# A change to a kernel

A Trainium2 kernel in Tile. Each change is traced through the code before it is run; then its result is given, and at the end why.

## The inputs

From the reference program:

~~~python
D_MODEL = 1024
BATCH = 1
SEQ = 1024
DEPTH = 1
N_MIXERS = 2
EPS = 1e-6
GLA_HEADS = 4
GLA_DK = D_MODEL // 2 // GLA_HEADS
GLA_DV = D_MODEL // GLA_HEADS
GLA_GATE_RANK = 16
GLA_GATE_TAU = 16.0
GLA_CHUNK = 64
GLA_IN = 2 * GLA_HEADS * GLA_DK + GLA_HEADS * GLA_DV + GLA_GATE_RANK + GLA_HEADS * GLA_DV
MLA_HEADS = 8
MLA_NOPE = 128
MLA_ROPE = 64
MLA_V = D_MODEL // MLA_HEADS
MLA_Q_LORA = D_MODEL // 4
MLA_KV_LORA = D_MODEL // 8
MLA_IN = MLA_Q_LORA + MLA_KV_LORA + MLA_ROPE
MLA_SCALE = (MLA_NOPE + MLA_ROPE) ** -0.5
ROPE_THETA = 10000.0
Q_BLOCK = 128
MOE_GROUPS = 8
MOE_PER_GROUP = 8
MOE_EXPERTS = MOE_GROUPS * MOE_PER_GROUP
MOE_TOPK = 2
MOE_FF = D_MODEL // 4
MOE_BLOCK = 128
CHUNK = 64
D_MIX = D_MODEL
SSD_WIDTH = D_MIX // 2
ATTN_WIDTH = D_MIX - SSD_WIDTH
SSD_HEAD_DIM = 64
SSD_HEADS = SSD_WIDTH // SSD_HEAD_DIM
SSD_GROUPS = 2
SSD_HPG = SSD_HEADS // SSD_GROUPS
SSD_STATE = 128
SSD_CONV = 4
SSD_CHUNK = CHUNK
ATTN_HEAD_DIM = 64
LEFT_CHUNKS = 8
def setup_inputs(seed=0):
    out = dict(first_inputs(seed))
    for name, value in second_inputs(seed + 1).items():
        if name != "x":
            out[name + "_2"] = value
    return out
def setup_inputs(seed=0):
    import zlib
    import numpy as np
    out = dict(_drawn_inputs(seed))
    spreads = {}
    factors = {'norm_mix_w_2': 2.916,
     'ssd_conv_b_2': 8.0,
     'd_skip_2': 23.2,
     'ssd_norm_w_2': 3.731,
     'rel_bias_2': 3.55,
     'norm_ffn_w_2': 2.987}
    for name, (base, spread) in spreads.items():
        noise = np.random.default_rng([zlib.crc32(name.encode()), seed]).standard_normal(out[name].shape)
        drawn = base * np.exp(spread * noise) if base else spread * noise
        out[name] = __import__('jax').numpy.asarray(drawn.astype(out[name].dtype))
    for name, factor in factors.items():
        out[name] = (out[name] * factor).astype(out[name].dtype)
    return out
~~~

## The kernel

This version passes the check below. Parts that the changes do not touch are left out, as marked.

~~~python
import itertools
from contextlib import ExitStack
import concourse.bass as bass
import concourse.tile as tile
from concourse import mybir
from concourse._compat import with_exitstack
F32 = mybir.dt.float32
F32R = mybir.dt.float32r
BF16 = mybir.dt.bfloat16
I32 = mybir.dt.int32
U32 = mybir.dt.uint32
ACT = mybir.ActivationFunctionType
# ... lines 13 to 19 left out
D = 1024
NT = 8
def bcast_rows(ap, n, parts=128):
    return bass.AP(tensor=ap.tensor, offset=ap.offset, ap=[[0, parts], [1, n]])
def interleave(main, *others):
    acc = [0.0] * len(others)
    live = [True] * len(others)
    for _ in main:
        for i, (g, rate) in enumerate(others):
            acc[i] += rate
            while live[i] and acc[i] >= 1.0:
# ... lines 31 to 33 left out
                except StopIteration:
                    live[i] = False
    for i, (g, _) in enumerate(others):
        if live[i]:
# ... lines 38 to 43 left out
    def __init__(self, pool, bufs=1):
        self.pool, self.bufs, self.n = pool, bufs, {}
    def tile(self, shape, dt, name, tag=None, bufs=None):
        tag = tag or name
        b = bufs or self.bufs
        i = self.n.get(tag, 0)
        self.n[tag] = i + 1
        return self.pool.tile(shape, dt, name=name, tag=f"{tag}_{i % b}", bufs=1)
# ... lines 52 to 64 left out
    def tile(self):
        i = self.n % self.N
        self.n += 1
        p = self.ps[i - 1] if i else self.p0
        return (p.tile([128, 8, 512], F32, name="w13", tag=f"w13_{i}", bufs=1),
                p.tile([128, 2, D], F32, name="w2", tag=f"w2_{i}", bufs=1))
# ... lines 71 to 105 left out
def phase_gla(k, x, attn_norm, w_in, w_gate, b_gate, out_norm, w_o, ffn_norm, w_group, w_expert,
# ... lines 107 to 112 left out
    with top:
# ... lines 114 to 149 left out
        def load_x(t):
            xt = hd.tile([128, D], F32, name="xt", tag=("tE", "tL", "qT")[t % 3])
            nc.sync.dma_start(out=xt, in_=x[t * 128:(t + 1) * 128, :])
            return xt
# ... lines 154 to 355 left out
            on = hd.tile([128, 256], F32, name="on", tag="on", bufs=2)
# ... lines 357 to 436 left out
        for i, _ in enumerate(pipeline(tile_in, NT)):
# ... lines 438 to 442 left out
        def mod_step(every):
            if next(ticks) % every == 0:
# ... lines 445 to 449 left out
        rest = pipeline(lambda t: core(0, t), NT, 3)
        for h in range(1, 4):
# ... lines 452 to 462 left out
            rest = pipeline(lambda t, h=h: core(h, t), NT, 4)
# ... lines 464 to 722 left out
        V.tensor_scalar(out=self.keep["slot"][:, t0:t1, :], in0=sl, scalar1=64.0 * 64.0, scalar2=None, op0=ALU.min)
# ... lines 724 to 747 left out
        slot=k.const.tile([128, NT, 2], I32, name="slot"), xrow=c.tile([128, 32], I32, name="xrow"))
# ... lines 749 to 758 left out
def phase_moe(k, h2_d, x1_d, yd, keep, slots, load_13, load_2, w0):
    tc, nc = k.tc, k.nc
    with ExitStack() as ctx:
# ... lines 762 to 853 left out
        with tc.If(most > CAP), ExitStack() as over:
            ov = Ring(over.enter_context(tc.tile_pool(name="m_ov", bufs=1)), 1)
            V = nc.vector
            blk = ov.tile([128, 64], F32, name="oblk")
            V.tensor_scalar(out=blk, in0=keep["cnt"], scalar1=-float(CAP), scalar2=0.0, op0=ALU.add, op1=ALU.max)
            bi = ov.tile([128, 64], I32, name="obi")
            V.tensor_scalar(out=bi, in0=blk, scalar1=63.0, scalar2=None, op0=ALU.add)
            V.tensor_single_scalar(out=bi, in_=bi, scalar=6, op=ALU.logical_shift_right)
            V.tensor_copy(blk, bi)
            one = ov.tile([128, 64], F32, name="oone")
            V.memset(one, 1.0)
            cum = ov.tile([128, 64], F32, name="ocum")
            V.tensor_tensor_scan(out=cum, data0=one, data1=blk, initial=0.0, op0=ALU.mult, op1=ALU.add)
            base = one
            V.tensor_tensor(out=base, in0=cum, in1=blk, op=ALU.subtract)
            i32 = ov.tile([128, 32], F32, name="oi32")
            nc.gpsimd.iota(i32, pattern=[[1, 32]], base=0, channel_multiplier=0, allow_small_or_imprecise_dtypes=True)
            j64 = sp.tile([128, 4, 64], F32, name="oj64", tag="hid", bufs=1)
            eb = ov.tile([128, 32], F32, name="oeb")
            for j in range(0, 32, 4):
                V.tensor_tensor(out=j64, in0=cum.unsqueeze(1).to_broadcast([128, 4, 64]),
                                in1=i32[:, j:j + 4].unsqueeze(2).to_broadcast([128, 4, 64]), op=ALU.is_le)
                V.tensor_reduce(out=eb[:, j:j + 4], in_=j64, axis=AX.X, op=ALU.add)
            ebi = ov.tile([128, 32], I32, name="oebi")
            V.tensor_scalar(out=ebi, in0=eb, scalar1=63.0, scalar2=None, op0=ALU.min)
            i128 = ov.tile([128, 128], F32, name="oi128")
            nc.gpsimd.iota(i128, pattern=[[1, 128]], base=0, channel_multiplier=0, allow_small_or_imprecise_dtypes=True)
            tok = ov.tile([128, NT], F32, name="otok")
            nc.gpsimd.iota(tok, pattern=[[128, NT]], base=1, channel_multiplier=1,
                           allow_small_or_imprecise_dtypes=True)
            tbl = pyp.tile([128, 512], F32, name="otbl", tag="mpy")[:, 0:32]
            sl = ov.tile([128, NT], F32, name="osl")
            ok = ov.tile([128, NT], F32, name="ook")
            si = ov.tile([128, 2, NT], I32, name="osi")
            lo = ov.tile([128, NT], F32, name="olo")
            hi = ov.tile([128, NT], F32, name="ohi")
            for c in range(2):
                pos = keep["pos"][:, :, c]
                for j in range(0, NT, 4):
                    V.tensor_tensor(out=j64, in0=keep["E"][:, j:j + 4, c, :],
                                    in1=base.unsqueeze(1).to_broadcast([128, 4, 64]), op=ALU.mult)
                    V.tensor_reduce(out=sl[:, j:j + 4], in_=j64, axis=AX.X, op=ALU.add)
                V.scalar_tensor_tensor(out=sl, in0=sl, scalar=64.0, in1=pos, op0=ALU.mult, op1=ALU.add)
                V.tensor_scalar(out=ok, in0=pos, scalar1=CAP - 0.5, scalar2=None, op0=ALU.is_gt)
                V.scalar_tensor_tensor(out=sl, in0=sl, scalar=-float(CAP), in1=ok, op0=ALU.add, op1=ALU.mult)
                V.tensor_copy(si[:, 0, :], sl)
                V.tensor_single_scalar(out=si[:, 1, :], in_=si[:, 0, :], scalar=7, op=ALU.logical_shift_right)
                V.tensor_single_scalar(out=si[:, 0, :], in_=si[:, 0, :], scalar=127, op=ALU.bitwise_and)
                V.tensor_copy(lo, si[:, 0, :])
                V.tensor_copy(hi, si[:, 1, :])
                for t in range(NT):
                    oh = sp.tile([128, 256], F32, name="ooh", tag="sg", bufs=1)[:, 0:128]
                    V.tensor_scalar(out=oh, in0=i128, scalar1=lo[:, t:t + 1], scalar2=None, op0=ALU.is_equal)
                    rhs = ov.tile([128, 32], F32, name="orhs")
                    V.tensor_scalar(out=rhs[:, 0:16], in0=i32[:, 0:16], scalar1=hi[:, t:t + 1],
                                    scalar2=ok[:, t:t + 1], op0=ALU.is_equal, op1=ALU.mult)
                    V.tensor_scalar(out=rhs[:, 16:32], in0=rhs[:, 0:16], scalar1=keep["gates"][:, t, c:c + 1],
                                    scalar2=None, op0=ALU.mult)
                    V.tensor_scalar(out=rhs[:, 0:16], in0=rhs[:, 0:16], scalar1=tok[:, t:t + 1], scalar2=None,
                                    op0=ALU.mult)
                    nc.tensor.matmul(tbl, oh, rhs, start=(c == 0 and t == 0), stop=(c == 1 and t == NT - 1))
            ox = ov.tile([128, 16], I32, name="oxrow")
            og = ov.tile([128, 16], F32, name="ogate")
            slot_rows(nc, ov, tbl, 16, ox, og)
            oc = ov.tile([128, 1], I32, name="oc")
            half = ov.tile([128, 2], I32, name="ohalf")
            V.memset(half, 0)
            V.memset(half[64:128, 0:1], 65536)
            V.memset(half[0:64, 1:2], 65536)
            for j in range(16):
                es = [nc.sync.value_load(ebi[0:1, 2 * j + i:2 * j + i + 1], min_val=0, max_val=63) for i in range(2)]
                wa, wb = load_pair(*es)
                gather(xg[j % 2], ox[:, j:j + 1])
                u = up(xg[j % 2], wa, wb)
                next(u)
                hT = down_t(next(u))
                y = down(hT, wa, wb, og[:, j:j + 1], None)
                for c in range(2):
                    V.tensor_tensor(out=oc, in0=ox[:, j:j + 1], in1=half[:, c:c + 1], op=ALU.bitwise_or)
                    xa = xg[2 + c]
                    rows = bass.IndirectOffsetOnAxis(ap=oc.bitcast(U32), axis=0)
                    nc.gpsimd.indirect_dma_start(out=xa, out_offset=None, in_=x1_d, in_offset=rows,
                                                 bounds_check=T - 1, oob_is_err=False)
# ... lines 937 to 949 stand in the diff
                live.remove(g)
        tick += 1
        yield
def load_mod(k, mod_d, norm_w, pool, j_scale, j_shift, name, temp):
    nc = k.nc
    a = pool.tile([128, D], F32, name=name + "a", bufs=1)
    nc.sync.dma_start(out=a, in_=bcast_rows(mod_d[j_scale:j_scale + 1, :], D))
    w = temp()
    nc.sync.dma_start(out=w, in_=bcast_rows(norm_w, D))
    s = pool.tile([128, D], F32, name=name + "s", bufs=1)
    nc.sync.dma_start(out=s, in_=bcast_rows(mod_d[j_shift:j_shift + 1, :], D))
    nc.vector.scalar_tensor_tensor(out=a, in0=a, scalar=1.0, in1=w, op0=ALU.add, op1=ALU.mult)
    return a, s
def phase_two(k, p, x1_d, yd, slot, mod_d, xr_d, out):
    tc, nc = k.tc, k.nc
    V, S, G = nc.vector, nc.scalar, nc.gpsimd
    top = ExitStack()
    def pool(stack, name, n, side="left", **kw):
        return Ring(stack.enter_context(tc.tile_pool(name=name, bufs=1, side=side, reuse_waits="tile", **kw)), n)
    with top:
        sm = pool(top, "c_sm", 4)
        hstack = ExitStack()
        with ExitStack() as mix:
            raw = pool(mix, "c_raw", 3)
            ry = ExitStack()
            yp = pool(ry, "c_y", 1, "right")
            yT = yp.tile([128, 4, T], F32, name="yT")
            rh = ExitStack()
            whl = pool(rh, "c_whl", 4, "right")
            hp = pool(rh, "c_h", 1, "right")
            hT = hp.tile([128, 2, 8, T], F32R, name="hT2")
            split_eng = [None]
            def wtile(src_ap, kn):
                r = raw.tile([128, 1024], F32, name="wraw2", tag="wraw2")
                nc.sync.dma_start(out=r.rearrange("p (k c) -> p k c", k=kn), in_=src_ap)
                w = whl.tile([128, 2, 1024], F32R, name="whl2", tag="whl2")
                k.hi_lo(w[:, 0, :], w[:, 1, :], r, split_eng[0])
                return w
            w_in = p["w_in"]
            def wcols(c0):
                return wtile(w_in[:, c0:c0 + 128].rearrange("(k p) c -> p k c", p=128), 8)
            def wrows(c0, k0):
                return wtile(w_in[k0 * 128:(k0 + 4) * 128, c0:c0 + 256].rearrange("(k p) c -> p k c", p=128), 4)
            def wrows512(c0, k0):
                return wtile(w_in[k0 * 128:(k0 + 2) * 128, c0:c0 + 512].rearrange("(k p) c -> p k c", p=128), 2)
            def projT(pd, w, evac):
                for half in range(2):
                    ps = pd.tile([128, 512], F32, name="pj2", tag="pj2")
                    sl = slice(half * 512, half * 512 + 512)
                    for kk in range(8):
                        cs = slice(kk * 128, kk * 128 + 128)
                        nc.tensor.matmul(ps, w[:, 0, cs], hT[:, 0, kk, sl], start=(kk == 0), stop=False)
                        yield
                        nc.tensor.matmul(ps, w[:, 0, cs], hT[:, 1, kk, sl], start=False, stop=False)
                        yield
                        nc.tensor.matmul(ps, w[:, 1, cs], hT[:, 0, kk, sl], start=False, stop=(kk == 7))
                        if kk == 7:
                            evac(ps, sl)
                        yield
            with ExitStack() as att:
                vp = pool(att, "c_v", 1, "right")
                v = vp.tile([128, NT, 512], F32, name="v")
                pd = pool(att, "c_pd", 2, space=PSUM)
                psT = pool(att, "c_pT", 1, space=PSUM)
                psY = pool(att, "c_pY", 1, space=PSUM)
                with ExitStack() as nrm:
                    np_ = pool(nrm, "c_n", 2, "right")
                    gf = np_.tile([128, D], F32, name="gfin", bufs=1)
                    nc.sync.dma_start(out=gf, in_=bcast_rows(p["final_norm1"], D))
                    ptr = pool(nrm, "c_ptr", 4, space=PSUM)
                    wv = []
                    ld = {}
                    def load(t):
                        sl = slice(t * 128, t * 128 + 128)
                        yt = np_.tile([128, 2 * D], F32, name="cy", tag="cy")
                        for c in range(2):
                            G.indirect_dma_start(
                                out=yt[:, c * D:(c + 1) * D], out_offset=None, in_=yd,
                                in_offset=bass.IndirectOffsetOnAxis(ap=slot[:, t, c:c + 1].bitcast(U32), axis=0),
                                bounds_check=4 * T, oob_is_err=False)
                        xt = np_.tile([128, D], F32, name="cx", tag="cx", bufs=4)
                        nc.sync.dma_start(out=xt, in_=x1_d[sl, :])
                        ld[t] = xt, yt
# ... lines 1033 to 1039 left out
                    def tile_norm(t):
                        xt, yt = ld.pop(t)
                        G.tensor_tensor(out=yt[:, 0:D], in0=yt[:, 0:D], in1=yt[:, D:2 * D], op=ALU.add)
                        yield
                        V.tensor_tensor(out=xt, in0=xt, in1=yt[:, 0:D], op=ALU.add)
                        if t + 2 < NT:
                            load(t + 2)
                        rs = k.rstd(sm, xt, D, "c1", junk())
                        yield
                        V.scalar_tensor_tensor(out=xt, in0=xt, scalar=rs, in1=gf, op0=ALU.mult, op1=ALU.mult)
                        nc.sync.dma_start(out=xr_d[t * 128:(t + 1) * 128, :], in_=xt)
                        rs = k.rstd(sm, xt, D, "c2", junk())
                        yield
                        h = np_.tile([128, D], F32, name="ch", tag="ch")
                        V.scalar_tensor_tensor(out=h, in0=xt, scalar=rs, in1=a_m, op0=ALU.mult, op1=ALU.mult)
# ... lines 1055 to 1077 left out
                    drain(pipeline(tile_norm, NT))
# ... lines 1079 to 1089 left out
                rev = bass.AP(tensor=R.tensor, offset=R.offset + 256, ap=[list(R.ap[0]), [-1, 256]])
# ... lines 1091 to 1100 left out
                def qk_proj(hp_, w0, box):
                    q = b1.tile([128, T], F32, name="q2", tag="q2")
                    kt = b1.tile([128, T], F32, name="k2", tag="k2")
                    def evq(ps, sl):
                        src = bass.AP(tensor=ps.tensor, offset=ps.offset + 127,
                                      ap=[list(ps.ap[0]), [128, 4], [-1, 128]])
# ... lines 1107 to 1113 left out
                def attend(hp_, q, kt, bias):
# ... lines 1115 to 1148 left out
                    def value(i, st, between):
# ... lines 1150 to 1174 left out
                        src = bass.AP(tensor=po.tensor, offset=po.offset + 127, ap=[list(po.ap[0]), [-1, 128]])
# ... lines 1176 to 1316 left out
            with ExitStack() as wa:
# ... lines 1318 to 1322 left out
                def split_y(t, eng=None):
                    sl = slice(t * 128, t * 128 + 128)
                    xt = bp.tile([128, D], F32, name="xa", tag="xa")
                    nc.sync.dma_start(out=xt, in_=xr_d[sl, :])
                    o = bp.tile([128, 2, 4, 128], F32R, name="oa", tag="oa")
                    k.hi_lo(o[:, 0, :, :], o[:, 1, :, :], yT[:, :, sl], eng)
                    res[t], oa[t] = xt, o
# ... lines 1330 to 1364 left out
            with ExitStack() as sd:
                c1 = pool(sd, "s_c", 1)
                s2 = pool(sd, "s_2", 2)
# ... lines 1368 to 1371 left out
                def h4():
                    return s2.tile([128, D], F32, name="h4", tag="h4", bufs=1)
# ... lines 1374 to 1406 left out
                    e = c1.tile([128, NT, 8], F32, name="e" + nm)
                    S.activation(out=e.rearrange("p t h -> p (t h)"), in_=ps, func=ACT.Exp)
                    ea[nm] = e
                st = None
                def h64(ap):
                    return ap.unsqueeze(2).to_broadcast([128, 8, 64])
                def v8(ap):
                    return ap.rearrange("p (h e) -> p h e", h=8)
                def tile_ssd(t):
                    nonlocal st
                    sl = slice(t * 128, t * 128 + 128)
                    sgr = []
                    for g in range(2):
                        r = s2.tile([128, 4, 128], F32, name="sgr", tag="sgr")
                        for h in range(4):
                            V.tensor_scalar(out=r[:, h, :], in0=upper, scalar1=adt[:, t, 4 * g + h:4 * g + h + 1],
                                            scalar2=None, op0=ALU.mult)
                        sgr.append(r)
                    px = pT.tile([128, 4, 128], F32, name="px", tag="str")
                    for j in range(4):
                        k.transpose(px[:, j, :], xT[:, j, sl])
                    xs = s2.tile([128, 512], F32, name="xs", tag="xs", bufs=3)
                    S.copy(out=xs, in_=px.rearrange("p a b -> p (a b)"))
                    pb = p1.tile([128, 4, 128], F32, name="pb", tag="pn")
                    for g in range(2):
                        k.transpose(pb[:, g, :], xT[:, 4 + g, sl])
                        nc.tensor.matmul(pb[:, 2 + g, :], xT[:, 4 + g, sl], xT[:, 6 + g, sl], start=True, stop=True)
                    Bt = s2.tile([128, 2, 128], F32, name="Bt", tag="Bt")
                    S.copy(out=Bt, in_=pb[:, 0:2, :])
                    cbm = s2.tile([128, 2, 128], F32, name="cbm", tag="cbm")
                    V.tensor_tensor(out=cbm, in0=pb[:, 2:4, :], in1=upper.unsqueeze(1).to_broadcast([128, 2, 128]),
                                    op=ALU.mult)
                    yield
                    L = s2.tile([128, 8, 128], F32, name="L", tag="L")
                    for g in range(2):
                        sg = p1.tile([128, 512], F32, name="seg", tag="seg", bufs=2)
                        nc.tensor.matmul(sg, lower, sgr[g].rearrange("p h l -> p (h l)"), start=True, stop=True)
                        S.activation(out=L[:, 4 * g:4 * g + 4, :].rearrange("p h l -> p (h l)"), in_=sg, func=ACT.Exp)
                    X = s2.tile([128, 512], F32, name="X", tag="X")
                    G.tensor_tensor(out=v8(X), in0=v8(xs), in1=h64(dt[:, t, :]), op=ALU.mult)
                    yield
                    for g, eng in ((0, V), (1, G)):
                        eng.tensor_tensor(out=L[:, 4 * g:4 * g + 4, :], in0=L[:, 4 * g:4 * g + 4, :],
                                          in1=cbm[:, g, :].unsqueeze(1).to_broadcast([128, 4, 128]), op=ALU.mult)
                    Xd = s2.tile([128, 512], F32, name="Xd", tag="Xd")
                    if t < NT - 1:
                        G.tensor_tensor(out=v8(Xd), in0=v8(X), in1=h64(ea["dec"][:, t, :]), op=ALU.mult)
                    yield
                    py = p1.tile([128, 512], F32, name="py", tag="py")
                    for h in range(8):
                        hs = slice(h * 64, h * 64 + 64)
                        if h % 2 == 0:
                            nc.tensor.matmul(py[:, h * 64:h * 64 + 128], xT[:, h // 2, sl], dskip[:, h // 2, :],
                                             start=True, stop=False, skip_group_check=True)
                        nc.tensor.matmul(py[:, hs], L[:, h, :], X[:, hs], start=False, stop=True, skip_group_check=True)
                    y = s2.tile([128, 512], F32, name="y", tag="y", bufs=3)
                    if t > 0:
                        pz = p1.tile([128, 512], F32, name="pz", tag="pz")
                        for g in range(2):
                            nc.tensor.matmul(pz[:, g * 256:g * 256 + 256], xT[:, 6 + g, sl],
                                             st[:, g * 256:g * 256 + 256], start=True, stop=True)
                    if t < NT - 1:
                        pn = p1.tile([128, 512], F32, name="pn", tag="pn")
                        for g in range(2):
                            nc.tensor.matmul(pn[:, g * 256:g * 256 + 256], Bt[:, g, :], Xd[:, g * 256:g * 256 + 256],
                                             start=True, stop=True)
                        ns = s2.tile([128, 512], F32, name="st", tag="st")
                        if t == 0:
                            V.tensor_copy(ns, pn)
                        else:
                            G.tensor_tensor(out=v8(ns), in0=v8(st), in1=h64(ea["tot"][:, t, :]), op=ALU.mult)
                            V.tensor_tensor(out=ns, in0=ns, in1=pn, op=ALU.add)
                        st = ns
                    if t > 0:
                        V.tensor_tensor(out=v8(y), in0=v8(pz), in1=h64(ea["acs"][:, t, :]), op=ALU.mult)
                        V.tensor_tensor(out=y, in0=y, in1=py, op=ALU.add)
                    else:
                        V.tensor_copy(y, py)
                    yield
                    V.tensor_tensor(out=y, in0=y, in1=z[:, t, :], op=ALU.mult)
# ... lines 1487 to 1493 stand in the diff
                    for j in range(4):
                        k.transpose(pt[:, j, :], y[:, j * 128:(j + 1) * 128])
                    o = s2.tile([128, 2, 4, 128], F32R, name="o4", tag="o4")
                    k.hi_lo(o[:, 0, :, :], o[:, 1, :, :], pt)
                    yield
                    for half in range(2):
                        cs = halves[half]
                        ps = pO.tile([128, 512], F32, name="po4", tag="po4")
                        mm_out(ps, o, wo, cs)
                        V.tensor_tensor(out=xt[:, cs], in0=ps, in1=xt[:, cs], op=ALU.add)
                        if half == 0:
                            yield
                    yield
                    nc.sync.dma_start(out=xr_d[sl, :], in_=xt)
                    h = h4()
                    rs = k.rstd(sm, xt, D, "c4", h)
                    yield
                    V.tensor_scalar(out=h, in0=xt, scalar1=rs, scalar2=None, op0=ALU.mult)
                    yield
                    for half in range(2):
                        ps = pT.tile([128, 4, 128], F32, name="ht4", tag="str")
                        for j in range(4):
                            kk = half * 4 + j
                            k.transpose(ps[:, j, :], h[:, kk * 128:(kk + 1) * 128])
                        for j in range(4):
                            kk = half * 4 + j
                            if half == 0:
                                S.activation(out=hF[:, kk, sl], in_=ps[:, j, :], func=ACT.Identity,
                                             scale=a_f[:, kk:kk + 1], bias=s_f[:, kk:kk + 1])
# ... lines 1523 to 1529 stand in the diff
                        rw += load_wout(3, 1)
                    split_wout(wo, j, rw[j])
                drain(pl)
        with ExitStack() as ff:
            raw = pool(ff, "f_raw", 3)
            w_up, w_dn = p["w_up"], p["w_down"]
            with ExitStack() as up:
                whl = pool(up, "f_whl", 2)
                fp = pool(up, "f_t", 2)
                pd = pool(up, "f_pd", 4, space=PSUM)
                cw = fp.tile([128, 3, 44], F32, name="fcw", bufs=1)
                nc.sync.dma_start(out=cw, in_=p["ffn_conv_w"].rearrange("t (k p) -> p t k", p=128),
                                  allow_slow_non_contiguous=True)
                def wload(c):
                    r = raw.tile([128, 1024], F32, name="wraw3", tag="wraw3")
                    nc.sync.dma_start(out=r.rearrange("p (k c) -> p k c", k=8),
                                      in_=w_up[:, c * 128:(c + 1) * 128].rearrange("(k p) c -> p k c", p=128))
                    return r
                def wsplit(r):
                    w = whl.tile([128, 2, 1024], F32R, name="whl3", tag="whl3")
                    k.hi_lo(w[:, 0, :], w[:, 1, :], r)
                    return w
                hq = pool(up, "f_hh", 1)
                hT = hq.tile([128, 2, 8, T], F32R, name="hT3")
                def split_h(kk):
                    k.hi_lo(hT[:, 0, kk, :], hT[:, 1, kk, :], hF[:, kk, :])
                order = [c for j in range(22) for c in (j, 22 + j)]
                rawq = {0: wload(order[0]), 1: wload(order[1])}
                nxt = wsplit(rawq.pop(0))
                for kk in range(8):
                    split_h(kk)
                hstack.close()
                actp = pool(ff, "f_act", 1, "right")
                act = actp.tile([128, 22, T], F32, name="act")
                def after(n, c, u, o):
                    for tap in (1, 0):
                        V.scalar_tensor_tensor(out=o, in0=u[:, tap:tap + T], scalar=cw[:, tap, c:c + 1], in1=o,
                                               op0=ALU.mult, op1=ALU.add)
                        yield
                    a = act[:, c % 22, :]
                    if c < 22:
                        S.activation(out=a, in_=o, func=ACT.Silu)
                    else:
                        V.tensor_tensor(out=a, in0=a, in1=o, op=ALU.mult)
                    yield
                rest = iter(())
                for n, c in enumerate(order):
                    w = nxt
                    if n + 2 < 44:
                        rawq[n + 2] = wload(order[n + 2])
                    u = fp.tile([128, T + 2], F32, name="u3", tag="u3")
                    G.memset(u[:, 0:2], 0.0)
                    o = fp.tile([128, T], F32, name="o3", tag="o3")
                    for half in range(2):
                        ps = pd.tile([128, 512], F32, name="pu", tag="pu")
                        sl = slice(half * 512, half * 512 + 512)
                        for kk in range(8):
                            cs = slice(kk * 128, kk * 128 + 128)
                            nc.tensor.matmul(ps, w[:, 0, cs], hT[:, 0, kk, sl], start=(kk == 0), stop=False)
                            nc.tensor.matmul(ps, w[:, 0, cs], hT[:, 1, kk, sl], start=False, stop=False)
                            nc.tensor.matmul(ps, w[:, 1, cs], hT[:, 0, kk, sl], start=False, stop=(kk == 7))
                        if half == 0:
                            next(rest, None)
                            if n + 1 < 44:
                                nxt = wsplit(rawq.pop(n + 1))
                            next(rest, None)
                        S.activation(out=o[:, sl], in_=ps, func=ACT.Identity, scale=cw[:, 2, c:c + 1])
                        S.copy(out=u[:, 2 + sl.start:2 + sl.stop], in_=ps)
                    drain(rest)
                    rest = after(n, c, u, o)
                drain(rest)
            with ExitStack() as dn:
                c1 = pool(dn, "d_c", 1)
                d2 = pool(dn, "d_2", 3)
                xo = pool(dn, "d_x", 1)
                pd = pool(dn, "d_pd", 8, space=PSUM)
                g_f = c1.tile([128, D], F32, name="g_f")
                nc.sync.dma_start(out=g_f, in_=bcast_rows(mod_d[5:6, :], D))
                fin = c1.tile([128, D], F32, name="fin")
                nc.sync.dma_start(out=fin, in_=bcast_rows(p["final_norm_w"], D))
                xt = []
                for t in range(NT):
                    x_ = xo.tile([128, D], F32, name=f"xf{t}")
                    nc.sync.dma_start(out=x_, in_=xr_d[t * 128:(t + 1) * 128, :])
                    xt.append(x_)
# ... lines 1615 to 1629 left out
                for i, (c, t0, nt, kk) in enumerate(steps):
# ... lines 1631 to 1643 left out
                    if kk == 21:
                        for t in range(t0, t0 + nt):
                            cs = slice(c * 512, c * 512 + 512)
                            V.tensor_tensor(out=xt[t][:, cs], in0=ps[t], in1=xt[t][:, cs], op=ALU.add)
                            if c == 1:
                                junk = c1.tile([128, D], F32, name="fj")
                                rs = k.rstd(sm, xt[t], D, "ff", junk)
                                V.scalar_tensor_tensor(out=xt[t], in0=xt[t], scalar=rs, in1=fin, op0=ALU.mult,
                                                       op1=ALU.mult)
                                nc.sync.dma_start(out=out[t * 128:(t + 1) * 128, :], in_=xt[t])
# ... lines 1654 to 1672 left out
    slots = Slots(k)
# ... lines 1674 to 1682 left out
def kernel(**inputs):
# ... lines 1684 to 1690 left out
    for name in _INS + list(_TWO.values()):
# ... lines 1692 to 1702 left out
~~~

## The check

Each version is built for the chip and then run in the instruction-level simulator with its race detector on. The run must end, and the outputs must be finite and agree with the reference within bounds. A version can fail by a data race, a semaphore race, a deadlock, NaN or inf, wrong values, a read of memory that it has not written, or a refusal by the build. The simulator fills memory that was never written with NaN and refuses most reads of bytes that still belong to an earlier tile. Tile gives a tile its slot at its first write; tiles of one tag take their slots in the order in which the code first writes them, while other ready work may be reordered; a deadlock over slots is found when the kernel is built. The race detector takes semaphore waits and drains, with what follows from them, as order. Queue order serves between TensorE's matmuls and transposes, except in the row-tile case below; on another engine it does not order a compute instruction's write after an earlier compute instruction's read, whatever the distance. It also counts as data races, when nothing orders them, two engines on one PSUM bank and 32-partition quadrant, reads included; two matmuls from different row tiles of one tiling mode into one bank and quadrant; and two Pool instructions in which different Q7 cores both read or both write the same 16 partitions, the cores being counted from each operand's start partition. A wait on an engine's compute instruction covers its earlier compute instructions. Most reads of SBUF or PSUM bytes last written under another tensor's name are refused, padding included.

## Change 1, to the kernel above

~~~diff
--- before.py
+++ after.py
@@ -937,13 +937,13 @@
                     V.tensor_tensor(out=xa, in0=xa, in1=y, op=ALU.add)
                     nc.gpsimd.indirect_dma_start(out=x1_d, out_offset=rows, in_=xa, in_offset=None,
                                                  bounds_check=T - 1, oob_is_err=False)
-def pipeline(make, n, every=1):
+def pipeline(make, n, every=1, order=1):
     live, started, tick = [], 0, 0
     while started < n or live:
         if started < n and tick % every == 0:
             live.append(make(started))
             started += 1
-        for g in list(live):
+        for g in live[::order]:
             try:
                 next(g)
             except StopIteration:
@@ -1487,7 +1487,7 @@
                     rs = k.rstd(sm, y, 512, "s", xs)
                     yield
                     V.scalar_tensor_tensor(out=y, in0=y, scalar=rs, in1=nw, op0=ALU.mult, op1=ALU.mult)
-                    xt = s2.tile([128, D], F32, name="xb4", tag="xb4")
+                    xt = s2.tile([128, D], F32, name="xb4", tag="xb4", bufs=3)
                     nc.sync.dma_start(out=xt, in_=xr_d[sl, :])
                     yield
                     pt = pT.tile([128, 4, 128], F32, name="pt4", tag="str")
@@ -1523,7 +1523,7 @@
                             else:
                                 V.tensor_scalar(out=hF[:, kk, sl], in0=ps[:, j, :], scalar1=a_f[:, kk:kk + 1],
                                                 scalar2=s_f[:, kk:kk + 1], op0=ALU.mult, op1=ALU.add)
-                pl = pipeline(tile_ssd, NT, 2)
+                pl = pipeline(tile_ssd, NT, 2, -1)
                 for j in range(4):
                     next(pl)
                     if j == 0:
~~~

### Trace

1. Hunks in order.
   - `pipeline` gains `order=1` and iterates `live[::order]` instead of `list(live)`.
   - The `xb4` tile gains `bufs=3`, so tags `xb4_0..2`, 4 KiB per partition each.
   - `pl = pipeline(tile_ssd, NT, 2, -1)`: within a tick the newest generator steps first. The code order of every `tile_ssd` tag has to be checked, with DRAM `xr_d` and carried `st`.

2. Generator mechanics. `live[::-1]` builds a new list, so `live.remove(g)` does not disturb the walk. Calls such as `pipeline(lambda t: core(0, t), NT, 3)` get `live[::1]`, also a copy. Their order is unchanged.

3. Tick table. Counting yields in `tile_ssd` gives segments 0 to 11, with two from the `half` loop and the yield after it (7 and 8). Tile t runs segment s at tick 2t+s in both versions. Tick 0: tile 0 seg 0. Tick 11: reversed, tile 5 seg 1, tile 4 seg 3, tile 3 seg 5, tile 2 seg 7, tile 1 seg 9, tile 0 seg 11. Last, tile 7 seg 11 at tick 25. Only accesses meeting inside one tick swap.

4. Does `st` reach the next tile in the right order? It is read and rebound only in seg 3, tile t at tick 2t+3 and tile t+1 at 2t+5. These are different ticks, so tile 1 reads tile 0's `ns`. The slot of `ns(t)` is next taken by t+2 at 2t+7, after the read at 2t+5. The carry holds.

5. Lifetimes against reuse, in ticks relative to 2t.
   - `sgr` 0–1, next 2. `xs` (3 slots) 0–4, next 6. `Bt` 0–3, next 4. `cbm` 0–2, next 4.
   - `L` and `X` 1–3, next 5. `Xd` 2–3, next 6. `y` (3) 3–6, next 9. `o4` 6–8, next 10.
   - `xb4` with 3 slots: loaded at 5, last read at 10 by `V.tensor_scalar(out=h, in0=xt...)`, next load at 11. Two slots would have put t+2's load at 9.
   - PSUM `pb` and `pn` share tag `pn` but finish inside even seg 0 and odd seg 3. `py`, `pz`, `seg` and `po4` also finish inside their segments.
   None is retaken before its last access in code.

6. `h4` is different: `bufs=1`, live 9–11, next at 11. In tick 11 the old order emitted tile 0's transposes of `h` before tile 1's `rs = k.rstd(sm, xt, D, "c4", h)`. Now tile 1's first write comes first in code, while tile 0 still has `k.transpose(ps[:, j, :], h[...])` to come. Are the bytes overwritten early? They are separate tiles; the second gets the slot only after the first's release, which depends on all of its accessors, the PE transposes included. So no early overwrite.

7. Could that wait close a cycle? Tile 0's transposes need `h(0)`, written in seg 10 at tick 10, and `str` slots. The `str` order is `px(5)`, `pt(2)` at tick 10, then `ht4` twice at tick 11. `px(5)` is drained by `S.copy(out=xs...)`; `xs(5)` follows `xs(2)`, last used at tick 8. `pt(2)` is drained by `k.hi_lo` into `o4`, whose earlier holder `o(0)` is done at tick 8. Nothing here needs `h(1)`.
   The count of `pT` is in left-out lines. With two slots the transposes need no Scalar or Vector work emitted after the blocked write. With one, half 1 needs half 0's `S.activation`, which itself takes no data from `h(1)` but is written after the blocked write on Scalar. There is no data cycle either way, but with one slot a fixed order on Scalar would close a cycle over slots.
   The version before had the same shape in `xb4`: with two slots, t+2's load at tick 9 stood before tile t's read at 10.

8. `xr_d`: tile t loads rows `sl` in seg 5 and stores them in seg 9. Tiles touch disjoint rows, and each store follows its load through `xt`. Swapping tiles changes no dependency.

9. `wo` and `hF`: `split_wout` runs over the first four `next(pl)` calls, ticks 0–3. The first `mm_out` is at tick 7. `hF` slices are per tile, and `drain(pl)` finishes them before `split_h`.

10. PSUM accumulation: each `py` group, its first matmul starting every column pair, is emitted wholly in seg 3. Banks are not shared across live tiles, so reversal does not interleave starts.

11. Space: `s2` grows by 4 KiB per partition, about 52 to 56 KiB. Other resident pools are partly in left-out lines, so the total cannot be formed. It remains a modest build risk.

12. Weighing. No fault is established. The riskiest new access is `h(t+1)`'s first write ahead of `h(t)`'s transposes, closed by the release wait and by the transposes' inputs, `V.tensor_scalar(out=h, in0=xt, ...)` and the two earlier `str` evacuations, not needing `h(t+1)`. A slot deadlock there, then space, are the residual risks. The forecast is a pass.

Verdict before the run: it passes the check (chance of passing: 75 in 100).

### Result

The version passed the check.

## Why change 1 passed

A near version deadlocked:

~~~text
DeadlockException: Deadlock detected!
Tile xb4_12902 (needed by I-12903, InstDMACopy from kernel.py::1491) is waiting for a slot of tag 'xb4_0' of pool 's_2' (bufs=1); all of that tag's slots are held by xb4_12710.
Tile pt4_13100 (needed by I-13101, InstMatmult from kernel.py::92) is waiting for a slot of tag 'str_0' of pool 's_pT' (bufs=1); all of that tag's slots are held by ht4_13054.
If the tiles on a line above must be live at the same time, raise bufs= for their tag or give some of them another tag.
  line 1699, in kernel: with _tile.TileContext(nc) as tc:
~~~

From that version to this one:

~~~diff
--- before.py
+++ after.py
@@ -1488,5 +1488,5 @@
                     yield
                     V.scalar_tensor_tensor(out=y, in0=y, scalar=rs, in1=nw, op0=ALU.mult, op1=ALU.mult)
-                    xt = s2.tile([128, D], F32, name="xb4", tag="xb4")
+                    xt = s2.tile([128, D], F32, name="xb4", tag="xb4", bufs=3)
                     nc.sync.dma_start(out=xt, in_=xr_d[sl, :])
                     yield
~~~

The place most likely to break was the `xb4` slot. The `tile_ssd` load `nc.sync.dma_start(out=xt, in_=xr_d[sl, :])` is in segment 5 (segments counted from 0), and the last read, `V.tensor_scalar(out=h, in0=xt, ...)`, is in segment 10. A tile starts every second tick. With `bufs=3`, tile t+3 loads at tick 2t+11, after tile t's last read at 2t+10, so no `xb4` first write stands in code before the accesses that free its slot.

The near version lacks only that `bufs=3`. With the pool's two slots, tile t+2 loads at tick 2t+9. Reversed stepping puts that load ahead of tile t's segment 9, with its `nc.sync` store from `xt`, and puts tile t+2's `pt4` ahead of tile t's segment 10. The message agrees on the load: `xb4_12902`, needed by InstDMACopy I-12903, waits for `xb4_0`, held by `xb4_12710`. Its second line is a further wait, `pt4_13100` for `str_0`, held by `ht4_13054`; an `ht4` tile belongs to segment 11, so that line does not itself show a `pt4` ahead of segment 10. Likely the load blocked the work that would have released its slot; the message does not print the whole cycle.

Oldest-first stepping with two slots passed: there tile t's store stood ahead of tile t+2's load within tick 2t+9, although segment 10, at 2t+10, still came after that load. The rule, a deadlock over slots found at build, comes from the message and the stated Tile behaviour.

On a chip. No chip run of this version is shown, and a pass in the simulator leaves that open.

The trace in hindsight. Step 5 decided it: `xb4` read last at 10, loaded again at 11, against 9 with two slots. Step 7 recalled the two-slot shape but did not note that reversal moves tile t+2's load ahead of tile t's store in the same tick.

One number is false. Step 11 says `s2` grows "about 52 to 56 KiB"; the printed `s2` tiles sum to 60 KiB, then 64 KiB.

Step 7 left the `pT` count open because its line is left out, and step 11 left the space total open. The pass settles both doubts for this build, along with the wait of `h` on its single slot.

To carry over. When a software pipeline is stepped newest first, check for each tile tag that the next holder's first write comes in code after the old holder's last access, same-tick order included, and count slots from that. A tag that fails this check is a risk to trace, not a sure deadlock: `h4` fails it in this version, and the version passed.
